# A change to a kernel

A Trainium2 kernel in Tile for eight cores. Each change is traced through the code before it is run; then its result is given, and at the end why.

## The inputs

From the reference program:

~~~python
D_MODEL = 1024
BATCH = 1
SEQ = 1024
DEPTH = 1
D_SSM = D_MODEL
SSM_GROUP = 16
N_SSM_GROUPS = D_SSM // SSM_GROUP
SSM_STATE = 64
DT_MIN = 1e-3
DT_MAX = 1e-1
D_CONV = D_MODEL
CONV_WIDTH = 31
D_FF = ((8 * D_MODEL // 3 + 127) // 128) * 128
FFN_RESIDUAL_SCALE = 0.5
D_IN_PROJ = D_SSM + 2 * D_CONV + 2 * D_MODEL
RMS_EPS = 1e-6
LN_EPS = 1e-5
kernel_name = "macaron_s5_conformer_gated_hybrid"
~~~

The reference program's inputs, by name, type and shape, before any split over the cores:

~~~text
x: bfloat16 [1, 1024, 1024]
norm_ffn1_g: bfloat16 [1, 1024]
w_ffn1_up: bfloat16 [1, 1024, 5632]
w_ffn1_down: bfloat16 [1, 2816, 1024]
norm_mix_g: bfloat16 [1, 1024]
w_in: bfloat16 [1, 1024, 5120]
ssm_a_re: bfloat16 [1, 64, 64]
ssm_a_im: bfloat16 [1, 64, 64]
ssm_log_dt: bfloat16 [1, 64]
ssm_b_re: bfloat16 [1, 64, 64, 16]
ssm_b_im: bfloat16 [1, 64, 64, 16]
ssm_c_re: bfloat16 [1, 64, 16, 64]
ssm_c_im: bfloat16 [1, 64, 16, 64]
ssm_d: bfloat16 [1, 1024]
w_ssm_glu: bfloat16 [1, 1024, 2048]
conv_dw_w: bfloat16 [1, 31, 1, 1024]
conv_dw_b: bfloat16 [1, 1024]
conv_ln_g: bfloat16 [1, 1024]
conv_ln_b: bfloat16 [1, 1024]
w_conv_pw: bfloat16 [1, 1024, 1024]
w_out: bfloat16 [1, 1024, 1024]
norm_ffn2_g: bfloat16 [1, 1024]
w_ffn2_up: bfloat16 [1, 1024, 5632]
w_ffn2_down: bfloat16 [1, 2816, 1024]
norm_final_g: bfloat16 [1024]
~~~

## The kernel

This version passes the check below. Parts that the changes do not touch are left out, as marked.

~~~python
import math
from contextlib import ExitStack
from concourse import bass, mybir
from concourse.libnrt import (
    PhysicalAddress,
    get_dma_mask_from_physical,
    logical_to_physical_core_id,
)
from concourse.masks import make_identity
BF = mybir.dt.bfloat16
F32 = mybir.dt.float32
ACT = mybir.ActivationFunctionType
OP = mybir.AluOpType
ALL = ("core_a", "core_b", "hbm")
D = 1024
DFF = 2816
HALF = DFF // 2
RMS_EPS = 1e-6
LN_EPS = 1e-5
HALVES = (slice(0, 512), slice(512, 1024))
LAST = (slice(0, 512), slice(512, 896), slice(896, 1024))
PIECES = (slice(0, 512), slice(512, 768), slice(768, 1024))
MAGIC = 12582912.0
TWO_PI = 6.283185
INV_2PI = 1.0 / (2.0 * math.pi)
C1 = 6.28125
C2 = 2.0 * math.pi - 6.28125
def input_shard_spec():
    return {
        "x": (None, ("core_a", "core_b"), None),
        "w_ffn1_down": (None, "hbm", None),
        "w_ffn2_down": (None, "hbm", None),
        "ssm_a_re": (None, ALL, None),
        "ssm_a_im": (None, ALL, None),
# ... lines 35 to 42 left out
    }
def phys_of(arm, r):
    base = arm.logical - arm.logical % 8
    return logical_to_physical_core_id(base + r, arm.node_id_4 & 1, trn_type="TRN2")
def kernel(tc, ins, outs):
    nc = tc.nc
    with (
        tc.sbuf_pool(name="ring", bufs=9) as ring,
        tc.sbuf_pool(name="const", bufs=1) as cp,
        tc.sbuf_pool(name="tmp", bufs=2) as tp,
        tc.psum_pool(name="ps", bufs=8) as pp,
    ):
        def ps(dtype=F32, n=512):
            return pp.tile([128, n], dtype, name="ps", tag="ps")
        with tc.manual_schedule():
            body(tc, nc, ins, outs[0], ring, cp, tp, ps)
def body(tc, nc, ins, out, ring, cp, tp, ps):
    V, S, G, T = nc.vector, nc.scalar, nc.gpsimd, nc.tensor
    groups = [list(range(8))]
    recv = cp.tile([128, D], F32, name="recv")
    h_all = cp.tile([128, 8, 8, 128], BF, name="h_all")
    y_all = cp.tile([128, 8, 128], BF, name="y_all")
    z_all = cp.tile([128, 8, 128], BF, name="z_all")
    x1 = cp.tile([128, D], F32, name="x1")
    junk = cp.tile([128, D], BF, name="junk")
    g1r = cp.tile([8, 128], BF, name="g1r")
    nc.sync.dma_start(out=g1r[:], in_=ins["norm_ffn1_g"][0].rearrange("(k p) -> k p", p=128))
    pid = nc.sync.partition_id()
    half = pid % 2
    xt = cp.tile([128, 2, D], BF, name="xt")
    hTp = cp.tile([128, D], BF, name="hTp")[:]
    tg = recv[:].bitcast(BF)
    xr = ins["x"][0]
    for i in range(2):
        nc.scalar.dma_start(out=xt[:, i, :], in_=xr[i * 128 : (i + 1) * 128, :])
    V.memset(junk[:, 0:512], 1.0)
    mhalf = cp.tile([128, 1], F32, name="mhalf")
    V.memset(mhalf[:], -0.5)
    dummy = cp.tile([128, 1], F32, name="dummy")
    ident = cp.tile([128, 128], BF, name="ident")
    make_identity(nc, ident[:])
    ident2 = cp.tile([128, 128], BF, name="ident2")
    V.tensor_scalar(ident2[:], ident[:], 2.0, None, op0=OP.mult)
    id32 = cp.tile([128, 32], BF, name="id32")
    V.tensor_tensor(out=id32[:], in0=ident[:, 0:32], in1=ident[:, 32:64], op=OP.add)
    V.tensor_tensor(out=id32[:], in0=id32[:], in1=ident[:, 64:96], op=OP.add)
    V.tensor_tensor(out=id32[:], in0=id32[:], in1=ident[:, 96:128], op=OP.add)
    def wtile():
        return ring.tile([128, 8 * 512], BF, name="w", tag="w")
    def cols(src2d, c0, n):
        return src2d[:, c0 if not isinstance(c0, int) else slice(c0, c0 + n)].rearrange("(k p) n -> p k n", p=128)
    def load_cols(src2d, c0, n):
        t = wtile()
        v = t[:, : 8 * n].rearrange("p (k n) -> p k n", k=8)
        nc.sync.dma_start(out=v, in_=cols(src2d, c0, n))
        return v
    def load_pair(src2d, c0, c1, n, nk):
        t = wtile()
        r = []
        for i, c in enumerate((c0, c1)):
            v = t[:, i * 8 * n : (i + 1) * 8 * n].rearrange("p (k n) -> p k n", k=8)
            for k in range(0, 8, 8 if i else nk):
                k1 = 8 if i else k + nk
                nc.sync.dma_start(out=v[:, k:k1], in_=cols(src2d[k * 128 : k1 * 128, :], c, n))
            r.append(v)
        return r
    def load_rows(src2d, k0, nk):
        t = wtile()
        v = t[:, : nk * D].rearrange("p (k n) -> p k n", k=nk)
        nc.sync.dma_start(out=v, in_=src2d[k0 * 128 : (k0 + nk) * 128, :].rearrange("(k p) n -> p k n", p=128))
        return v
# ... lines 114 to 116 left out
    sin["ldt"] = cp.tile([128, 8], BF, name="ldt")
    q.dma_start(out=sin["ldt"][:], in_=ins["ssm_log_dt"][0].partition_broadcast(128))
    arow = sin["arow"] = cp.tile([8, 4, 64], BF, name="arow")
    for i, nm in enumerate(("ssm_a_re", "ssm_a_im")):
        q.dma_start(out=arow[:, 2 * i, :], in_=ins[nm][0])
    cw = cp.tile([32, 128], BF, name="cw")
    lnr = cp.tile([24, 128], BF, name="lnr")
    nc.scalar.dma_start(out=cw[0:31, :], in_=ins["conv_dw_w"][0, :, 0, :])
    nc.scalar.dma_start(out=cw[31:32, :], in_=ins["conv_dw_b"][:, :])
    crow = sin["crow"] = cp.tile([128, 3, 64], BF, name="crow")
    S.activation(dummy[:], mhalf[:], ACT.Exp)
    hv = V.partition_id() % 2
    hpi = cp.tile([128, 1], F32, name="hpi")
    V.memset(hpi[:], math.pi / 2)
    onef = cp.tile([128, 128], F32, name="onef")
    V.memset(onef[:], 1.0)
    ones = cp.tile([128, 1], BF, name="ones")
    V.memset(ones[:], 1.0 / D)
    gate = cp.tile([1, 256], F32, name="gate")
    dummy2 = cp.tile([1, 64], F32, name="dummy2")
    def transpose_rows(src, n, nm):
        p = ps(BF, 1024)
        T.transpose(p[:, :n], src, ident[:n, :n])
        t = cp.tile([128, n], F32, name=nm)
        V.tensor_copy(t[:], p[:, :n])
        return t
    def rstd_of(parts, name):
        acc = None
        for p in parts:
            t = tp.tile([128, 1], F32, name="ms")
            if acc is None:
                V.tensor_scalar(t[:], p, 1.0 / D, RMS_EPS, op0=OP.mult, op1=OP.add)
            else:
                V.scalar_tensor_tensor(out=t[:], in0=p, scalar=1.0 / D, in1=acc[:], op0=OP.mult, op1=OP.add)
            acc = t
        r = cp.tile([128, 1], F32, name=name)
        G.tensor_tensor(out=r[:], in0=acc[:], in1=mhalf[:], op=OP.pow)
        return r
    def residual_norm(x, base, scale, psums, gb, name, hout, pieces=PIECES):
        xg = tp.tile([128, 512], F32, name="xg", tag="t2")
        sums, accs = [], []
        def mean(i):
            t = tp.tile([128, 1], F32, name="ms")
            if i:
                V.scalar_tensor_tensor(out=t[:], in0=sums[i][:], scalar=1.0 / D, in1=accs[-1][:], op0=OP.mult, op1=OP.add)
            else:
                V.tensor_scalar(t[:], sums[i][:], 1.0 / D, RMS_EPS, op0=OP.mult, op1=OP.add)
            accs.append(t)
        for i, (p, sl) in enumerate(zip(psums, pieces)):
            V.scalar_tensor_tensor(out=x[:, sl], in0=p[:, : sl.stop - sl.start], scalar=scale, in1=base[:, sl], op0=OP.mult, op1=OP.add)
            s1 = tp.tile([128, 1], F32, name="ss")
            S.activation(junk[:, sl], x[:, sl], ACT.Square, accum_out=s1[:])
            if i < 2:
                cs = slice(i * 512, i * 512 + 256)
                G.tensor_tensor(out=xg[:, i * 256 : (i + 1) * 256], in0=x[:, cs], in1=gb[:, cs], op=OP.mult)
            sums.append(s1)
            if i:
                mean(i - 1)
        r = cp.tile([128, 1], F32, name="rstd" + name)
        sd = tp.tile([128, 1], F32, name="ms")
        S.activation(sd[:], sums[2][:], ACT.Sqrt, scale=1.0 / D, bias=accs[-1][:])
        V.reciprocal(r[:], sd[:])
        for c in range(4):
            cs = slice(c * 256, (c + 1) * 256)
            if c % 2:
                V.scalar_tensor_tensor(out=hout[:, cs], in0=x[:, cs], scalar=r[:], in1=gb[:, cs], op0=OP.mult, op1=OP.mult)
            else:
                S.activation(hout[:, cs], xg[:, c * 128 : c * 128 + 256], ACT.Copy, scale=r[:])
    def transposed(src, dst):
        for h in range(2):
            p = ps(BF, 1024)
            for k in range(4):
                T.transpose(p[:, k * 128 : (k + 1) * 128], src[:, (h * 4 + k) * 128 : (h * 4 + k + 1) * 128], ident[:])
            o = dst[:, h * 4 : h * 4 + 4, :].rearrange("p k t -> p (k t)")
            if h:
                V.tensor_copy(o, p[:, :512])
            else:
                S.copy(o, p[:, :512])
    def to_partner(cc, src, dst, sem):
        for arm in tc.SwitchCoreId([mybir.EngineType.Pool], n=128):
            pd = phys_of(arm, arm.logical % 8 ^ 1)
            pa_ = PhysicalAddress.from_phys(pd)
            assert get_dma_mask_from_physical(arm.pa.phys, pd) == 0xFFFF
            cc.remote_dma_fused([
                bass.RemoteDMATransfer(
                    dma_engine_mask=0xFFFF,
                    srcs=[src],
                    dsts=[bass.Dst(dst(arm.logical) if callable(dst) else dst, rid=pa_.rid, pnc=pa_.pnc, write_sem=sem.sem)],
                )
            ])
    def rms_bcast(wp, dgr):
        p = ps()
        T.matmul(p[:, 0:256], lhsT=onef[:], rhs=dgr[:].rearrange("p a t -> p (a t)"), start=True, stop=True)
        rbc = wp.tile([128, 256], F32, name="rbc")
        V.tensor_copy(rbc[:], p[:, 0:256])
        return rbc
    def ffn_up(wu, hx, split, lead, rms, late, more=None, loaded=None):
        steps = []
        def load(c0):
            n = min(256, HALF - c0)
            steps.append((c0, n, load_pair(wu, bass.ds(half * HALF + c0, n), bass.ds(half * HALF + (DFF + c0), n), n, 4 if c0 == 0 else 8)))
        cuts = list(range(0, HALF, 256))
        for c0 in cuts[:3]:
            load(c0)
            if loaded:
                loaded(c0 // 256)
        def mms(ps2, step, toks):
            for p, wt in zip(ps2, step[2]):
                for tok in toks:
                    for i in range(step[1] // 128):
                        for k in range(8):
                            if tok is None:
                                o, r = p[:, i * 256 : (i + 1) * 256], hx[:, :, k, :]
                            else:
                                o, r = p[:, i * 256 + tok * 128 : i * 256 + (tok + 1) * 128], hx[:, tok, k, :]
                            T.matmul(o, lhsT=wt[:, k, i * 128 : (i + 1) * 128], rhs=r, start=k == 0, stop=k == 7)
        pending = []
        def finish_late():
            dsts, w, a, b = pending.pop(0)
            tok = lambda x, ts: x[:, : w * 256].rearrange("p (a t) -> p a t", a=w)[:, :, ts]
            for o, ts in dsts:
                V.tensor_tensor(out=o, in0=tok(a, ts), in1=tok(b, ts), op=OP.mult)
        def finish(ps2, step):
            w = step[1] // 128
            m = w * 256
            rb = rbc[:].unsqueeze(1).to_broadcast([128, w, 256])
            tok = lambda a: a.rearrange("p (a t) -> p a t", a=w)
            gt = tp.tile([128, 512], F32, name="gt", tag="t1")
            sg = tp.tile([128, 512], F32, name="sg", tag="t0")
            sr = tp.tile([128, 512], F32, name="sr", tag="t2")
# ... lines 247 to 254 left out
        first = [(ps(), ps()) for st in steps[: max(split, 1)]]
        def part(i, ks):
            for k in ks:
                for ps2, st in zip(first, steps):
                    for p, wt in zip(ps2, st[2]):
                        T.matmul(p[:, i * 256 : i * 256 + 128], lhsT=wt[:, k, i * 128 : (i + 1) * 128], rhs=hx[:, 0, k, :], start=k == 0, stop=k == 7)
        if split:
# ... lines 262 to 268 left out
            more()
            for c0 in cuts[3:]:
                load(c0)
            for ps2, st in zip(first, steps):
                mms(ps2, st, (1,))
        else:
            for c0 in cuts[3:]:
                load(c0)
            mms(first[0], steps[0], (0, 1))
        for st in steps[len(first) : lead]:
            first.append((ps(), ps()))
            mms(first[-1], st, (None,))
        rbc = rms()
        dst, hook = late()
        for ps2, st in zip(first, steps):
            finish(ps2, st)
        for st in steps[len(first) :]:
            ps2 = (ps(), ps())
            mms(ps2, st, (None,))
            finish(ps2, st)
        finish_late()
        yield
    def ffn_down(gT, wd, tok, pieces, cuts=(0, 11)):
        r = [ps() for sl in pieces]
        for k0, k1 in zip(cuts, cuts[1:]):
            for p, sl in zip(r, pieces):
                for k in range(k0, k1):
                    T.matmul(p[:, : sl.stop - sl.start], lhsT=gT(k)[:, tok * 128 : (tok + 1) * 128], rhs=wd[k // 4][:, k % 4, sl], start=k == 0, stop=k == 10)
        return r
    cc1 = tc.collective(replica_groups=groups, shared_outs=[recv[:], h_all[:], y_all[:], z_all[:], hTp], sems=6)
    wbs = ExitStack()
    with cc1 as cc:
        sems = cc.sems
        with tc.sbuf_pool(name="wa", bufs=1, reuse_waits="tile") as wp:
            h1T = wp.tile([128, 2, 8, 128], BF, name="h1T", tag="h1T")
            junk2 = wp.tile([128, D], BF, name="junk2", tag="sx")
            gen = ssm_constants(nc, sin, cp, wp, tp, ps, ident, hpi, ssm)
            p = ps()
            def warm(n):
                for i in range(n):
                    T.matmul(p[:], lhsT=junk[:, 0:128], rhs=junk[:, 0:512], start=True, stop=True)
            warm(6)
            g1c = transpose_rows(g1r[:], 8, "g1c")
            for i in range(2):
                pa, pb = ps(), ps()
                for k in range(8):
                    p = (pb if k // 4 else pa)[:, k % 4 * 128 : (k % 4 + 1) * 128]
                    T.matmul(p, lhsT=xt[:, i, k * 128 : (k + 1) * 128], rhs=ident[:], start=True, stop=True)
                for k in range(4):
                    S.activation(h1T[:, i, k, :], pa[:, k * 128 : (k + 1) * 128], ACT.Copy, scale=g1c[:, k : k + 1])
                V.tensor_tensor(
                    out=h1T[:, i, 4:8, :],
                    in0=pb[:].rearrange("p (k t) -> p k t", k=4),
                    in1=g1c[:, 4:8].unsqueeze(2).to_broadcast([128, 4, 128]),
                    op=OP.mult,
                )
            next(gen)
            cw4 = wp.tile([32, 4, 4, 32], BF, name="cw4")
            V.tensor_copy(cw4[:], cw[:].rearrange("k (b c) -> k b c", b=4).unsqueeze(2).to_broadcast([32, 4, 4, 32]))
            ssq = []
            for i in range(2):
                ss = tp.tile([128, 1], F32, name="ss")
                if i:
                    V.scalar_tensor_tensor(out=junk[:], in0=xt[:, i, :], scalar=1.0, in1=xt[:, i, :], op0=OP.mult, op1=OP.mult, accum_out=ss[:])
                else:
                    S.activation(junk2[:], xt[:, i, :], ACT.Square, accum_out=ss[:])
                ssq.append(ss)
            dsk = sin["dsk"] = wp.tile([128, 8, 16], BF, name="dsk")
            q.dma_start(out=dsk[:].rearrange("i g o -> i (g o)"), in_=ins["ssm_d"][0].partition_broadcast(128))
            sin["b"] = [wp.tile([128, 8, 16], BF, name="bA"), wp.tile([128, 8, 16], BF, name="bB")]
            def small_loads(step):
                if step == 1:
                    for i, nm in enumerate(("ssm_c_re", "ssm_c_im", "ssm_c_re")):
                        nc.sync.dma_start(out=crow[:, i, :], in_=ins[nm][0].rearrange("g o s -> (g o) s"))
                if step == 2:
                    with nc.allow_non_contiguous_dma(reason="small parameter"):
                        for t, nms in zip(sin["b"], (("ssm_b_re", "ssm_b_im"), ("ssm_b_im", "ssm_b_re"))):
                            for i, nm in enumerate(nms):
                                nc.sync.dma_start(out=t[i * 64 : (i + 1) * 64], in_=ins[nm][0].rearrange("g s i -> s g i"))
# ... lines 348 to 350 left out
            dgr1 = cp.tile([128, 2, 128], F32, name="dgr1", tag="dgr")
            for i, nm in enumerate(("conv_ln_g", "conv_ln_b", "norm_ffn2_g")):
                q.dma_start(out=lnr[i * 8 : i * 8 + 8, :], in_=rows8(nm))
            wcol = cp.tile([128, 4, 36], BF, name="wcol")
            cb4 = cp.tile([128, 4], F32, name="cb4")
            def taps():
                p = ps(BF, 1024)
                for b in range(4):
                    T.transpose(p[:, b * 32 : (b + 1) * 32], cw4[:, b].rearrange("k r c -> k (r c)"), ident[:32, :32])
                pv = p[:, :128].rearrange("p (b k) -> p b k", b=4)
                G.memset(wcol[:], 0.0)
                for r in range(4):
                    sl = slice(32 * r, 32 * r + 32)
                    S.copy(wcol[sl, :, r + 2 : r + 33], pv[sl, :, 0:31])
                S.copy(cb4[:], pv[:, :, 31])
            def rms1():
                for i in range(2):
                    V.tensor_scalar(dgr1[:, i, :], ident[:], rst[i][:], None, op0=OP.mult)
                r = rms_bcast(wp, dgr1)
                taps()
                next(gen)
                return r
            gmb = cp.tile([128, D], BF, name="gmb", tag="gb")
            def hook(i):
                if i == 3:
                    q.dma_start(out=gmb[:], in_=ins["norm_mix_g"][0].partition_broadcast(128))
                if i == 0:
                    next(gen)
                if i < 4:
                    next(gen)
            g1t = [wp.tile([128, 2 if i < 5 else 1, 256], BF, name="g1t%d" % i) for i in range(6)]
            g1T = lambda k: g1t[k // 2][:, k % 2, :]
            def g1_dst(a, w):
                t = g1t[a // 2]
                return [(t[:, :w, bass.ds(hv * 128, 128)], slice(0, 128)), (t[:, :w, bass.ds(128 - hv * 128, 128)], slice(128, 256))]
            for _ in ffn_up(ins["w_ffn1_up"][0], h1T, 0, 1, rms1, lambda: (g1_dst, hook), None, small_loads):
                pass
            wd = [load_rows(ins["w_ffn1_down"][0], k0, min(4, 11 - k0)) for k0 in (0, 4, 8)]
            win = ins["w_in"][0]
            gate_cols = lambda c: load_cols(win, bass.ds(half * D + (3 * D + c * 512), 512), 512)
            wgate = [gate_cols(0)]
            for i in range(2):
                next(gen)
            S.activation(dummy[:], onef[:, 0:1], ACT.Sqrt)
            pa, pb = ffn_down(g1T, wd, 1, HALVES, (0, 8, 11))
            send = wp.tile([128, D], F32, name="send", tag="sx")
            for sl, p in zip(HALVES, (pa, pb)):
                S.activation(send[:, sl], p[:], ACT.Copy, scale=0.5)
            to_partner(cc, send[:], recv[:], sems[0])
            G.memset(gate[:, 0:64], 0.0)
            V.tensor_copy(x1[:], xt[:].rearrange("p a d -> p (a d)")[:, bass.ds(hv * D, D)])
            cc.wait_inc(sems[0], 16, acquire=[recv[:]])
            nc.sync.dma_start(out=dummy2[:], in_=gate[:, 0:64])
            wgate.append(gate_cols(1))
            wuv = wtile()[:, : 8 * 384].rearrange("p (k s n) -> p k s n", k=8, s=3)
            for s in (0, 2, 1):
                nc.sync.dma_start(out=wuv[:, :, s, :], in_=win[:, bass.ds(pid * 128 + s * D, 128)].rearrange("(k p) n -> p k n", p=128))
            wgl = ins["w_ssm_glu"][0]
            wglu = []
            def later_weights():
                nc.sync.dma_start(out=dummy2[:], in_=gate[:, 64:128])
                wglu.extend([load_cols(wgl, o, 512) for o in (D, 0, D + 512, 512)])
            pcs = ffn_down(g1T, wd, 0, PIECES)
            for sl, eng in zip(HALVES, (V, G)):
                eng.tensor_tensor(out=x1[:, sl], in0=recv[:, sl], in1=x1[:, sl], op=OP.add)
            hb = cp.tile([128, D], BF, name="hb", tag="hb")
            residual_norm(x1, x1, 0.5, pcs, gmb, "m", hb)
            next(gen)
            hT = cp.tile([128, 8, 128], BF, name="hT")
            transposed(hb, hT)
            to_partner(cc, hT[:].rearrange("p k t -> p (k t)"), hTp, sems[4])
            inc = cc.remote_dma_broadcast_einops(
                h_all[:].rearrange("p r k t -> p r (k t)"), hT[:].rearrange("p k t -> p (k t)"), remote_sem=sems[1], repeat="R p f -> S p R f"
            )
            G.memset(gate[:, 64:128], 0.0)
            later_weights()
            next(gen)
            dgw = cp.tile([128, 4, 36, 32], BF, name="dgw")
            def dgw_block(b):
                G.tensor_tensor(
                    out=dgw[:, b],
                    in0=id32[:].unsqueeze(1).to_broadcast([128, 36, 32]),
                    in1=wcol[:, b].unsqueeze(2).to_broadcast([128, 36, 32]),
                    op=OP.mult,
                )
            dgw_block(0)
            cc.wait_inc(sems[4], 16, acquire=[hTp])
            dgw_block(1)
            cc.wait_inc(sems[1], inc, acquire=[h_all[:]])
            dgw_block(2)
            dgw_block(3)
        wp = wbs.enter_context(tc.sbuf_pool(name="wb", bufs=1, reuse_waits="tile"))
        tgs = [wp.tile([128, D], BF, name="tg%d" % i) for i in range(2)]
        for src, t in zip((hT[:], hTp.rearrange("p (k t) -> p k t", k=8)), tgs):
            for c in range(2):
                p = ps()
                for k in range(8):
                    T.matmul(p[:], lhsT=src[:, k, :], rhs=wgate[c][:, k, :], start=k == 0, stop=k == 7)
                S.activation(t[:, c * 512 : (c + 1) * 512], p[:], ACT.Tanh, scale=0.5)
        nc.sync.dma_start(out=tg[:, bass.ds(half * D, D)], in_=tgs[0][:])
        to_partner(cc, tgs[1][:], lambda r: tg[:, r % 2 * D : (r % 2 + 1) * D], sems[5])
        lnc = transpose_rows(lnr[:], 24, "lnc")
        S.activation(dummy[:], mhalf[:], ACT.Gelu_apprx_tanh)
        zb = wp.tile([128, 4, 256], BF, name="zb")
        z4 = wp.tile([128, 4, 264], BF, name="z4")
        wc = wp.tile([128, 8, 129], BF, name="wc")
        ws = wp.tile([128, 8, 129], BF, name="ws")
# ... lines 458 to 460 left out
        u = wp.tile([128, 8, 8, 16], BF, name="u", tag="c2")
        uT = wp.tile([128, 128, 8], BF, name="uT", tag="d2")
        U = wp.tile([128, 8, 128], BF, name="U", tag="e2")
        def project(p, s, h, k0=0, k1=8):
            for k in range(k0, k1):
                T.matmul(p[:], lhsT=wuv[:, k, s, :], rhs=h_all[:, h * 4 : h * 4 + 4, k, :], start=k == 0, stop=k == 7)
        def gate_in(h, pg, pv):
            th = tp.tile([128, 512], F32, name="th", tag="t0")
            S.activation(th[:], pg[:], ACT.Tanh, scale=0.5)
            yield
            V.scalar_tensor_tensor(
# ... lines 472 to 479 left out
        def phase_copies(h, eng):
            for b in range(4):
                for r in range(4):
                    o = z4[32 * (3 - r) : 32 * (3 - r) + 32, b, 8 + h * 128 : 8 + (h + 1) * 128]
                    eng(o, zb[32 * b : 32 * b + 32, r, h * 128 : (h + 1) * 128])
# ... lines 485 to 513 left out
        zsc = wp.tile([128, 8, 128], F32, name="zsc", tag="a4")
        wsc = wp.tile([128, 8, 128], F32, name="wsc", tag="b4")
# ... lines 516 to 526 left out
        def rotate(h):
            gs = halves[h]
            t1 = tp.tile([128, 512], F32, name="t1")
            t2 = tp.tile([128, 512], F32, name="t2", tag="t2")
            V.tensor_tensor(out=t1[:], in0=pV[h][0][:], in1=fl(ssm["cos"][:, gs]), op=OP.mult)
            V.tensor_tensor(out=t2[:], in0=pV[h][1][:], in1=fl(ssm["sin"][:, gs]), op=OP.mult)
            G.tensor_tensor(out=fl(zsc[:, gs]), in0=t1[:], in1=t2[:], op=OP.add)
        def scan(h):
            gs = halves[h]
            V.tensor_tensor_scan(out=fl(wsc[:, gs]), data0=fl(ssm["dec"][:, gs]), data1=fl(zsc[:, gs]), initial=0.0, op0=OP.mult, op1=OP.add)
        def unrotate(h, t, m, eng):
            gs = halves[h]
            eng.tensor_tensor(out=t[:, gs, 1:129], in0=wsc[:, gs], in1=ssm[m][:, gs], op=OP.mult)
# ... lines 540 to 558 left out
        zc4 = wp.tile([128, 4, 256], BF, name="zc4")
        zc = wp.tile([128, 8, 4, 32], BF, name="zc")
        def conv(b):
            p = ps()
            for e in range(9):
                T.matmul(
                    p[:, 0:256],
                    lhsT=dgw[:, b, 4 * e : 4 * e + 4, :].rearrange("p r c -> p (r c)"),
                    rhs=z4[:, b, e : e + 256],
                    start=e == 0,
                    stop=e == 8,
                )
            V.tensor_scalar(zc4[:, b, :], p[:, 0:256], 0.5, cb4[:, b : b + 1], op0=OP.mult, op1=OP.add)
            for r in range(4):
                o = zc[32 * b : 32 * b + 32, :, 3 - r, :]
                i = zc4[32 * r : 32 * r + 32, b, :].rearrange("p (s t) -> p s t", s=8)
                (V.tensor_copy, V.tensor_copy, S.copy, G.tensor_copy)[r](o, i)
        yg = wp.tile([128, 8, 8, 16], BF, name="yg")
        yT = wp.tile([128, 8, 16, 8], BF, name="yT")
        def ssm_out(h):
            p = ps()
            for g4 in range(4):
                g = h * 4 + g4
                o = p[:, g4 * 128 : (g4 + 1) * 128]
                T.matmul(o, lhsT=U[:, g, :], rhs=ssm["T"][:, g, :], start=True, stop=False)
                T.matmul(o, lhsT=wc[:, g, 0:128], rhs=ssm["C"][:, g, :], start=False, stop=False)
                T.matmul(o, lhsT=ws[:, g, 0:128], rhs=ssm["Cx"][:, g, :], start=False, stop=True)
            S.activation(yg[:, :, h * 4 : h * 4 + 4, :], p[:].rearrange("c (g j o) -> c j g o", g=4, j=8), ACT.Gelu_apprx_tanh)
# ... lines 587 to 590 left out
        for j in range(8):
            T.transpose(yp[:, j * 128 : (j + 1) * 128], yg[:, j].rearrange("c g o -> c (g o)"), ident[:])
        for jh in range(2):
            o = yT[:, :, :, jh * 4 : jh * 4 + 4].rearrange("p r c j -> p j (r c)")
            i = yp[:, jh * 512 : jh * 512 + 512].rearrange("p (j c) -> p j c", j=4)
            if jh:
                V.tensor_copy(o, i)
            else:
                S.copy(o, i)
        inc_y = cc.remote_dma_broadcast_einops(y_all[:], yT[:].rearrange("p r c j -> p r (c j)"), remote_sem=sems[2], rearrange="R p S f -> S p R f")
        conv(1)
        conv(2)
        conv(3)
        S.activation(dummy[:], mhalf[:], ACT.Silu)
        inc_z = cc.remote_dma_broadcast_einops(z_all[:], zc[:].rearrange("p s r t -> p s (r t)"), remote_sem=sems[3], rearrange="R p S f -> S p R f")
        G.memset(gate[:, 128:192], 0.0)
        cc.wait_inc(sems[5], 16, acquire=[recv[:]])
        cc.wait_inc(sems[2], inc_y, acquire=[y_all[:]])
        cc.wait_inc(sems[3], inc_z, acquire=[z_all[:]])
    f_all = h_all[:].rearrange("p r k t -> p r (k t)")
    h2T = cp.tile([128, 2, 8, 128], BF, name="h2T", tag="xt")
    dg2 = cp.tile([128, 2, 128], F32, name="dg2")
    with tc.collective(replica_groups=groups, shared_outs=[h_all[:], h2T[:, 1], dg2[:, 1, :], recv[:]], sems=7) as cc:
        sems = cc.sems
        with wbs:
            def ln_stats():
                z2 = wp.tile([128, 8, 128], BF, name="z2", tag="c2")
                V.tensor_tensor(out=z2[:], in0=z_all[:], in1=z_all[:], op=OP.mult)
                pm = ps()
                for i, src in enumerate((z_all, z2)):
                    for k in range(8):
                        T.matmul(pm[:, i : i + 1], lhsT=src[:, k, :], rhs=ones[:], start=k == 0, stop=k == 7)
                mu = wp.tile([128, 2], F32, name="mu")
                V.tensor_copy(mu[:], pm[:, 0:2])
                var = wp.tile([128, 1], F32, name="var")
                V.tensor_tensor(out=var[:], in0=mu[:, 0:1], in1=mu[:, 0:1], op=OP.mult)
                V.tensor_tensor(out=var[:], in0=mu[:, 1:2], in1=var[:], op=OP.subtract)
                V.tensor_scalar(var[:], var[:], 0.0, LN_EPS, op0=OP.max, op1=OP.add)
                rs = wp.tile([128, 1], F32, name="rs")
                G.tensor_tensor(out=rs[:], in0=var[:], in1=mhalf[:], op=OP.pow)
                dgr = cp.tile([128, 2, 128], F32, name="dgr", tag="dgr")
                V.tensor_scalar(dgr[:, 0, :], ident[:], mu[:, 0:1], None, op0=OP.mult)
                V.tensor_scalar(dgr[:, 1, :], ident[:], rs[:], None, op0=OP.mult)
                return dgr
            zn = wp.tile([128, 8, 128], F32, name="zn", tag="b4")
            zm = wp.tile([128, 8, 128], F32, name="zm", tag="a4")
            zs = wp.tile([128, 8, 128], BF, name="zs", tag="d2")
            def layer_norm(dgr):
                pb = ps()
                T.matmul(pb[:, 0:256], lhsT=onef[:], rhs=dgr[:].rearrange("p a t -> p (a t)"), start=True, stop=True)
                bc = lambda a: a.unsqueeze(1).to_broadcast([128, 4, 128])
                for h in range(2):
                    ks = slice(h * 4, h * 4 + 4)
                    V.tensor_tensor(out=zm[:, ks], in0=z_all[:, ks], in1=bc(pb[:, 0:128]), op=OP.subtract)
                    V.tensor_tensor(out=zn[:, ks], in0=zm[:, ks], in1=bc(pb[:, 128:256]), op=OP.mult)
                    for k in range(h * 4, h * 4 + 4):
                        S.activation(
                            zs[:, k, :].rearrange("p (t r) -> p r t", r=4),
                            zn[:, k, :].rearrange("p (r t) -> p r t", r=4),
                            ACT.Silu,
                            scale=lnc[:, k : k + 1],
                            bias=lnc[:, 8 + k : 9 + k],
                        )
            ya = wp.tile([128, D], BF, name="ya")
# ... lines 655 to 657 left out
            def glu(i):
                p = ps()
                for k in range(8):
                    T.matmul(p[:], lhsT=y_all[:, k, :], rhs=wglu[i][:, k, :], start=k == 0, stop=k == 7)
                return p
            def glu_gate(pg):
                th = tp.tile([128, 512], F32, name="th", tag="t0")
                S.activation(th[:], pg[:], ACT.Tanh, scale=0.5)
                return th
            def glu_out(c, th, pv):
                cs = slice(c * 512, (c + 1) * 512)
                t1 = tp.tile([128, 512], F32, name="t1")
                V.scalar_tensor_tensor(out=t1[:], in0=th[:], scalar=1.0, in1=pv[:], op0=OP.add, op1=OP.mult)
                V.scalar_tensor_tensor(out=ya[:, cs], in0=tg[:, cs], scalar=1.0, in1=t1[:], op0=OP.add, op1=OP.mult)
# ... lines 672 to 678 left out
            yb = wp.tile([128, D], BF, name="yb", tag="e2")
            mT = wp.tile([128, 8, 128], BF, name="mT")
            pp2 = [ps() for sl in PIECES]
            def pointwise(c, kh):
                sl = PIECES[c]
                a = sl.start % 512
                for k in range(kh * 4, kh * 4 + 4):
                    T.matmul(pp2[c][:, : sl.stop - sl.start], lhsT=zs[:, k, :], rhs=wpw[sl.start // 512][:, k, a : a + sl.stop - sl.start], start=k == 0, stop=k == 7)
            def mix(c):
                sl = PIECES[c]
                V.scalar_tensor_tensor(out=yb[:, sl], in0=tg[:, D + sl.start : D + sl.stop], scalar=1.0, in1=pp2[c][:, : sl.stop - sl.start], op0=OP.add, op1=OP.mult)
            def mix_T(c):
                k0, k1 = PIECES[c].start // 128, PIECES[c].stop // 128
                p = ps()
                for k in range(k0, k1):
                    ks = slice(k * 128, (k + 1) * 128)
                    o = p[:, (k - k0) * 128 : (k - k0 + 1) * 128]
                    T.matmul(o, lhsT=ya[:, ks], rhs=ident[:], start=True, stop=False)
                    T.matmul(o, lhsT=yb[:, ks], rhs=ident2[:], start=False, stop=True)
                o = mT[:, k0:k1, :].rearrange("p k t -> p (k t)")
                (S.copy if c == 0 else V.tensor_copy)(o, p[:, : (k1 - k0) * 128])
# ... lines 700 to 709 left out
            po = [ps(), ps()]
            def out_proj(kh, c, ks=None):
                for k in ks or range(kh * 4, kh * 4 + 4):
                    T.matmul(po[c][:], lhsT=mT[:, k, :], rhs=wo[c][:, k, :], start=k == 0, stop=k == 7)
# ... lines 714 to 717 left out
            x2b = cp.tile([128, D], BF, name="x2b", tag="hb")
            ss = []
            pt = [ps(BF, 1024), ps(BF, 1024)]
            def x2(c):
                sl = slice(c * 256, c * 256 + 256)
                a = c % 2 * 256
                V.scalar_tensor_tensor(out=x2b[:, sl], in0=po[c // 2][:, a : a + 256], scalar=0.25, in1=x1[:, sl], op0=OP.mult, op1=OP.add)
            def x2_T(c):
# ... lines 726 to 728 left out
                if c == 3:
                    V.tensor_tensor(
                        out=h2T[:, 0, 6:8, :],
                        in0=p.rearrange("p (k t) -> p k t", k=2),
                        in1=lnc[:, 22:24].unsqueeze(2).to_broadcast([128, 2, 128]),
                        op=OP.mult,
                    )
                else:
                    for k in range(2):
                        S.activation(h2T[:, 0, c * 2 + k, :], p[:, k * 128 : (k + 1) * 128], ACT.Copy, scale=lnc[:, 16 + c * 2 + k : 17 + c * 2 + k])
            def square(i):
                s1 = tp.tile([128, 1], F32, name="ss")
                S.activation(junk[:, HALVES[i]], x2b[:, HALVES[i]], ACT.Square, accum_out=s1[:])
                ss.append(s1[:])
            x2(0)
            x2(1)
# ... lines 745 to 747 left out
            x2_T(1)
            late2 = {}
            up2 = ffn_up(ins["w_ffn2_up"][0], h2T, 2, 2, lambda: rms_bcast(late2["wp"], dg2), lambda: (late2["dst"], lambda i: None), lambda: nc.sync.dma_start(out=dummy2[:], in_=gate[:, 192:256]))
            next(up2)
            x2(2)
# ... lines 753 to 758 left out
            next(up2)
            to_partner(cc, h2T[:, 0].rearrange("p k t -> p (k t)"), h2T[:, 1].rearrange("p k t -> p (k t)"), sems[0])
            G.memset(gate[:, 192:256], 0.0)
            for i, p in enumerate(po):
                sl = slice(i * 512, (i + 1) * 512)
                V.scalar_tensor_tensor(out=x1[:, sl], in0=p[:], scalar=0.25, in1=x1[:, sl], op0=OP.mult, op1=OP.add)
            r2 = rstd_of(ss, "rstdf")
            V.tensor_scalar(dg2[:, 0, :], ident[:], r2[:], None, op0=OP.mult)
            to_partner(cc, dg2[:, 0, :], dg2[:, 1, :], sems[1])
            gfb = cp.tile([128, D], BF, name="gfb", tag="gb")
            q.dma_start(out=gfb[:], in_=ins["norm_final_g"][:].partition_broadcast(128))
            cc.wait_inc(sems[0], 16, acquire=[h2T[:, 1]])
            cc.wait_inc(sems[1], 16, acquire=[dg2[:, 1, :]])
        with tc.sbuf_pool(name="wc", bufs=1, reuse_waits="tile") as wp:
            g2T = wp.tile([128, 11, 256], BF, name="g2T")
            late2.update(wp=wp, dst=lambda a, w: [(g2T[:, a : a + w, :], slice(0, 256))])
            next(up2)
            S.activation(dummy[:], onef[:, 0:1], ACT.Sqrt)
            nc.sync.dma_start(out=dummy2[:], in_=dg2[0:1, 1, 0:64])
            wd = [load_rows(ins["w_ffn2_down"][0], k0, min(4, 11 - k0)) for k0 in (0, 4, 8)]
            pa, pb = ffn_down(lambda k: g2T[:, k, :], wd, 1, HALVES)
            send = wp.tile([128, D], F32, name="send")
            S.copy(send[:, 0:512], pa[:])
            V.tensor_copy(send[:, 512:1024], pb[:])
            to_partner(cc, send[:], recv[:], sems[2])
            cc.wait_inc(sems[2], 16, acquire=[recv[:]])
            pcs = ffn_down(lambda k: g2T[:, k, :], wd, 0, LAST)
            V.scalar_tensor_tensor(out=x1[:], in0=recv[:], scalar=0.5, in1=x1[:], op0=OP.mult, op1=OP.add)
            fo = wp.tile([128, D], BF, name="fo")
            residual_norm(x1, x1, 0.5, pcs, gfb, "z", fo, LAST)
            orow = out[0].rearrange("(r p) d -> p r d", p=128)
            nc.sync.dma_start(out=orow[:, 0, :], in_=fo[:])
            cuts = [slice(i * 256, (i + 1) * 256) for i in range(4)]
            for i, cs in enumerate(cuts):
                for arm in tc.SwitchCoreId([mybir.EngineType.Pool], n=128):
                    me = arm.logical % 8
                    if me and i == 0:
                        pd = phys_of(arm, 0)
                        pa_ = PhysicalAddress.from_phys(pd)
                        m = get_dma_mask_from_physical(arm.pa.phys, pd)
                        for c, sem in zip(cuts, sems[3:]):
                            cc.remote_dma_fused([
                                bass.RemoteDMATransfer(
                                    dma_engine_mask=m,
                                    srcs=[fo[:, c]],
                                    dsts=[bass.Dst(f_all[:, me, c], rid=pa_.rid, pnc=pa_.pnc, write_sem=sem.sem)],
                                )
                            ])
                    elif me == 0:
                        n = sum(bin(get_dma_mask_from_physical(phys_of(arm, r), arm.pa.phys)).count("1") for r in range(1, 8))
                        cc.wait_inc(sems[3 + i], n, acquire=[f_all[:, :, cs]])
                nc.sync.dma_start(out=orow[:, 1:8, cs], in_=f_all[:, 1:8, cs])
def ssm_constants(nc, sin, cp, wp, tp, ps, ident, hpi, res):
    V, S, G, T = nc.vector, nc.scalar, nc.gpsimd, nc.tensor
    n = [0]
    def small(shape, dtype=F32, pool=None):
        n[0] += 1
        return (pool or wp).tile(shape, dtype, name="sc%d" % n[0])
    mul = lambda o, a, b: V.tensor_tensor(out=o, in0=a, in1=b, op=OP.mult)
    add = lambda o, a, b: V.tensor_tensor(out=o, in0=a, in1=b, op=OP.add)
    sub = lambda o, a, b: V.tensor_tensor(out=o, in0=a, in1=b, op=OP.subtract)
    arow, ldt = sin["arow"], sin["ldt"]
    dt = small([128, 8])
# ... lines 822 to 829 left out
    NP = 17
# ... lines 831 to 838 left out
    V.tensor_copy(kf[:], ki[:])
    kb = kf[:].unsqueeze(2).to_broadcast([128, NP, 8])
    lam = small([128, 8])
    mul(lam[:], dt[:], ar)
    pl = small([128, NP, 8])
    mul(pl[:], kb, lam[:].unsqueeze(1).to_broadcast([128, NP, 8]))
    mag = small([128, NP, 8])
    S.activation(mag[:], pl[:], ACT.Exp)
# ... lines 847 to 853 left out
    V.scalar_tensor_tensor(out=red[:], in0=rn[:], scalar=-C1, in1=th[:], op0=OP.mult, op1=OP.add)
    V.scalar_tensor_tensor(out=red[:], in0=rn[:], scalar=-C2, in1=red[:], op0=OP.mult, op1=OP.add)
# ... lines 856 to 863 left out
    yield
    def sincos(x, shape, eng, st, ct):
        t = small(shape)
        eng.tensor_scalar(t[:], x, MAGIC, MAGIC, op0=OP.add, op1=OP.subtract)
        eng.tensor_tensor(out=x, in0=x, in1=t[:], op=OP.subtract)
        S.activation(st, x, ACT.Sin, scale=TWO_PI)
        V.scalar_tensor_tensor(out=t[:], in0=x, scalar=-1.0, in1=x, op0=OP.mult, op1=OP.max)
        S.activation(ct, t[:], ACT.Sin, scale=-TWO_PI, bias=hpi[:])
    sn = small([128, NP, 8])
    cs = small([128, NP, 8])
# ... lines 874 to 896 left out
    ph = wp.tile([128, 8, 128], F32, name="ph", tag="sx")
    res["cos"] = small([128, 8, 128], F32, cp)
    turn = res["sin"] = small([128, 8, 128], F32, cp)
    def phases(gs):
        for g in gs:
            S.activation(ph[:, g], cf[:], ACT.Copy, scale=f8[:, g : g + 1])
            S.activation(turn[:, g], cf[:], ACT.Identity, scale=f8[:, g : g + 1], bias=magic[:])
# ... lines 904 to 928 left out
    def pw(a, j0, nj):
        return a[:, j0 : j0 + nj, :].rearrange("p j g -> p g j").unsqueeze(3).to_broadcast([128, 8, nj, 16])
    def vv(a, nj):
        return a[:].unsqueeze(2).to_broadcast([128, 8, nj, 16])
    def begin(p1, x, p2, y, j0, nj):
        w1 = wp.tile([128, 8, 9, 16], F32, name="w1", tag="w1")
        w2 = wp.tile([128, 8, 9, 16], F32, name="w2", tag="w2")
        G.tensor_tensor(out=w2[:, :, :nj], in0=pw(p2, j0, nj), in1=vv(y, nj), op=OP.mult)
        mul(w1[:, :, :nj], pw(p1, j0, nj), vv(x, nj))
        return w1[:, :, :nj], w2[:, :, :nj]
# ... lines 939 to 959 left out
    V.scalar_tensor_tensor(out=turn[:], in0=turn[:], scalar=MAGIC, in1=ph[:], op0=OP.subtract, op1=OP.subtract)
# ... lines 961 to 986 left out
    for nm, src in (("B", Bs), ("Bx", Bxs)):
# ... lines 988 to 1005 left out
~~~

## The check

Each version is built for the chip and then run in the instruction-level simulator with its race detector on. The run must end, and the outputs must be finite and agree with the reference within bounds. A version can fail by a data race, a semaphore race, a deadlock, NaN or inf, wrong values, a read of memory that it has not written, or a refusal by the build. The simulator fills memory that was never written with NaN and refuses most reads of bytes that still belong to an earlier tile. Tile gives a tile its slot at its first write; tiles of one tag take their slots in the order in which the code first writes them, while other ready work may be reordered; a deadlock over slots is found when the kernel is built.

## Change 1, to the kernel above

~~~diff
--- before.py
+++ after.py
@@ -18,7 +18,8 @@
 RMS_EPS = 1e-6
 LN_EPS = 1e-5
 HALVES = (slice(0, 512), slice(512, 1024))
-LAST = (slice(0, 512), slice(512, 896), slice(896, 1024))
+HC = 512
+LAST = (slice(0, 384), slice(384, 512))
 PIECES = (slice(0, 512), slice(512, 768), slice(768, 1024))
 MAGIC = 12582912.0
 TWO_PI = 6.283185
@@ -60,7 +61,9 @@
     V, S, G, T = nc.vector, nc.scalar, nc.gpsimd, nc.tensor
     groups = [list(range(8))]
     recv = cp.tile([128, D], F32, name="recv")
-    h_all = cp.tile([128, 8, 8, 128], BF, name="h_all")
+    hbuf = cp.tile([128, 8, 2 * (HC + 4)], BF, name="hbuf")
+    h_all = hbuf[:, :, 0:D].rearrange("p r (k t) -> p r k t", k=8)
+    f_all = hbuf[:].rearrange("p r (s c) -> p r s c", s=2)
     y_all = cp.tile([128, 8, 128], BF, name="y_all")
     z_all = cp.tile([128, 8, 128], BF, name="z_all")
     x1 = cp.tile([128, D], F32, name="x1")
@@ -200,7 +203,7 @@
             cc.remote_dma_fused([
                 bass.RemoteDMATransfer(
                     dma_engine_mask=0xFFFF,
-                    srcs=[src],
+                    srcs=[src(arm.logical) if callable(src) else src],
                     dsts=[bass.Dst(dst(arm.logical) if callable(dst) else dst, rid=pa_.rid, pnc=pa_.pnc, write_sem=sem.sem)],
                 )
             ])
@@ -295,7 +298,7 @@
                 for k in range(k0, k1):
                     T.matmul(p[:, : sl.stop - sl.start], lhsT=gT(k)[:, tok * 128 : (tok + 1) * 128], rhs=wd[k // 4][:, k % 4, sl], start=k == 0, stop=k == 10)
         return r
-    cc1 = tc.collective(replica_groups=groups, shared_outs=[recv[:], h_all[:], y_all[:], z_all[:], hTp], sems=6)
+    cc1 = tc.collective(replica_groups=groups, shared_outs=[recv[:], hbuf[:], y_all[:], z_all[:], hTp], sems=6)
     wbs = ExitStack()
     with cc1 as cc:
         sems = cc.sems
@@ -420,7 +423,7 @@
             transposed(hb, hT)
             to_partner(cc, hT[:].rearrange("p k t -> p (k t)"), hTp, sems[4])
             inc = cc.remote_dma_broadcast_einops(
-                h_all[:].rearrange("p r k t -> p r (k t)"), hT[:].rearrange("p k t -> p (k t)"), remote_sem=sems[1], repeat="R p f -> S p R f"
+                hbuf[:, :, 0:D], hT[:].rearrange("p k t -> p (k t)"), remote_sem=sems[1], repeat="R p f -> S p R f"
             )
             G.memset(gate[:, 64:128], 0.0)
             later_weights()
@@ -436,7 +439,7 @@
             dgw_block(0)
             cc.wait_inc(sems[4], 16, acquire=[hTp])
             dgw_block(1)
-            cc.wait_inc(sems[1], inc, acquire=[h_all[:]])
+            cc.wait_inc(sems[1], inc, acquire=[hbuf[:]])
             dgw_block(2)
             dgw_block(3)
         wp = wbs.enter_context(tc.sbuf_pool(name="wb", bufs=1, reuse_waits="tile"))
@@ -597,6 +600,7 @@
                 V.tensor_copy(o, i)
             else:
                 S.copy(o, i)
+        G.memset(f_all[:, 1:8, :, HC - 4 : HC + 4], 0.0)
         inc_y = cc.remote_dma_broadcast_einops(y_all[:], yT[:].rearrange("p r c j -> p r (c j)"), remote_sem=sems[2], rearrange="R p S f -> S p R f")
         conv(1)
         conv(2)
@@ -607,10 +611,10 @@
         cc.wait_inc(sems[5], 16, acquire=[recv[:]])
         cc.wait_inc(sems[2], inc_y, acquire=[y_all[:]])
         cc.wait_inc(sems[3], inc_z, acquire=[z_all[:]])
-    f_all = h_all[:].rearrange("p r k t -> p r (k t)")
+    xp = z_all[:].rearrange("p r t -> p (r t)").bitcast(F32)
     h2T = cp.tile([128, 2, 8, 128], BF, name="h2T", tag="xt")
     dg2 = cp.tile([128, 2, 128], F32, name="dg2")
-    with tc.collective(replica_groups=groups, shared_outs=[h_all[:], h2T[:, 1], dg2[:, 1, :], recv[:]], sems=7) as cc:
+    with tc.collective(replica_groups=groups, shared_outs=[hbuf[:, 1:8, :], h2T[:, 1], dg2[:, 1, :], recv[:], xp], sems=7) as cc:
         sems = cc.sems
         with wbs:
             def ln_stats():
@@ -765,49 +769,106 @@
             r2 = rstd_of(ss, "rstdf")
             V.tensor_scalar(dg2[:, 0, :], ident[:], r2[:], None, op0=OP.mult)
             to_partner(cc, dg2[:, 0, :], dg2[:, 1, :], sems[1])
-            gfb = cp.tile([128, D], BF, name="gfb", tag="gb")
-            q.dma_start(out=gfb[:], in_=ins["norm_final_g"][:].partition_broadcast(128))
             cc.wait_inc(sems[0], 16, acquire=[h2T[:, 1]])
             cc.wait_inc(sems[1], 16, acquire=[dg2[:, 1, :]])
+            def half_cols(r, other):
+                o = (r + other) % 2 * HC
+                return slice(o, o + HC)
+            G.tensor_copy(dummy2[:], dg2[0:1, 1, 0:64])
+            to_partner(cc, lambda r: x1[:, half_cols(r, 1)], xp, sems[4])
+            cc.wait_inc(sems[4], 16, acquire=[xp])
         with tc.sbuf_pool(name="wc", bufs=1, reuse_waits="tile") as wp:
-            g2T = wp.tile([128, 11, 256], BF, name="g2T")
-            late2.update(wp=wp, dst=lambda a, w: [(g2T[:, a : a + w, :], slice(0, 256))])
+            g2t = [wp.tile([128, 2 if i < 5 else 1, 256], BF, name="g2t%d" % i) for i in range(6)]
+            def g2_dst(a, w):
+                t = g2t[a // 2]
+                return [(t[:, :w, bass.ds(hv * 128, 128)], slice(0, 128)), (t[:, :w, bass.ds(128 - hv * 128, 128)], slice(128, 256))]
+            late2.update(wp=wp, dst=g2_dst)
             next(up2)
             S.activation(dummy[:], onef[:, 0:1], ACT.Sqrt)
+            gfb = cp.tile([128, D], BF, name="gfb", tag="gb")
             nc.sync.dma_start(out=dummy2[:], in_=dg2[0:1, 1, 0:64])
-            wd = [load_rows(ins["w_ffn2_down"][0], k0, min(4, 11 - k0)) for k0 in (0, 4, 8)]
-            pa, pb = ffn_down(lambda k: g2T[:, k, :], wd, 1, HALVES)
-            send = wp.tile([128, D], F32, name="send")
-            S.copy(send[:, 0:512], pa[:])
-            V.tensor_copy(send[:, 512:1024], pb[:])
-            to_partner(cc, send[:], recv[:], sems[2])
-            cc.wait_inc(sems[2], 16, acquire=[recv[:]])
-            pcs = ffn_down(lambda k: g2T[:, k, :], wd, 0, LAST)
-            V.scalar_tensor_tensor(out=x1[:], in0=recv[:], scalar=0.5, in1=x1[:], op0=OP.mult, op1=OP.add)
-            fo = wp.tile([128, D], BF, name="fo")
-            residual_norm(x1, x1, 0.5, pcs, gfb, "z", fo, LAST)
-            orow = out[0].rearrange("(r p) d -> p r d", p=128)
-            nc.sync.dma_start(out=orow[:, 0, :], in_=fo[:])
-            cuts = [slice(i * 256, (i + 1) * 256) for i in range(4)]
-            for i, cs in enumerate(cuts):
+            wd = [wtile()[:, : nk * D].rearrange("p (k n) -> p k n", k=nk) for nk in (4, 4, 3)]
+            for other in (1, 0):
+                for i, v in enumerate(wd):
+                    nk = v.shape[1]
+                    c = bass.ds(HC - half * HC, HC) if other else bass.ds(half * HC, HC)
+                    nc.sync.dma_start(
+                        out=v[:, :, other * HC : (other + 1) * HC],
+                        in_=ins["w_ffn2_down"][0][i * 512 : i * 512 + nk * 128, c].rearrange("(k p) n -> p k n", p=128),
+                    )
+            nc.sync.dma_start(out=gfb[:, 0:HC], in_=ins["norm_final_g"][bass.ds(half * HC, HC)].partition_broadcast(128))
+            xs = wp.tile([128, 2, HC], F32, name="xs")
+            xf = xs[:].rearrange("p s c -> p (s c)")
+            V.tensor_copy(xf[:, bass.ds(hv * HC, HC)], x1[:, bass.ds(hv * HC, HC)])
+            V.tensor_copy(xf[:, bass.ds(HC - hv * HC, HC)], xp)
+            def down(p, st, sl, ks):
+                for k in ks:
+                    T.matmul(p[:, : sl.stop - sl.start], lhsT=g2t[k // 2][:, k % 2, st * 128 : (st + 1) * 128], rhs=wd[k // 4][:, k % 4, sl], start=k == 0, stop=k == 10)
+            send = wp.tile([128, 2, HC], F32, name="send")
+            pso = [ps(), ps()]
+            rest = slice(HC, 2 * HC)
+            for ks in (range(8), range(8, 11)):
+                for st in range(2):
+                    down(pso[st], st, rest, ks)
+            for st in range(2):
+                S.activation(send[:, st], pso[st][:], ACT.Copy, scale=0.5)
+                to_partner(cc, send[:, st], recv[:, st * HC : (st + 1) * HC], sems[2 + st])
+            def own(st):
+                pq = []
+                for sl in LAST:
+                    pq.append(ps())
+                    down(pq[-1], st, sl, range(11))
+                cc.wait_inc(sems[2 + st], 16, acquire=[recv[:, st * HC : (st + 1) * HC]])
+                V.tensor_tensor(out=xs[:, st], in0=recv[:, st * HC : (st + 1) * HC], in1=xs[:, st], op=OP.add)
+                for i, (p, sl) in enumerate(zip(pq, LAST)):
+                    V.scalar_tensor_tensor(out=xs[:, st, sl], in0=p[:, : sl.stop - sl.start], scalar=0.5, in1=xs[:, st, sl], op0=OP.mult, op1=OP.add)
+                    S.activation(junk[:, sl], xs[:, st, sl], ACT.Square, accum_out=f_all[:, 0, st, HC + 2 * i : HC + 2 * i + 2].bitcast(F32))
+                    V.tensor_tensor(out=f_all[:, 0, st, sl], in0=xs[:, st, sl], in1=gfb[:, sl], op=OP.mult)
+            def gather(send_st, wait_st):
                 for arm in tc.SwitchCoreId([mybir.EngineType.Pool], n=128):
                     me = arm.logical % 8
-                    if me and i == 0:
+                    if me and send_st is not None:
                         pd = phys_of(arm, 0)
                         pa_ = PhysicalAddress.from_phys(pd)
-                        m = get_dma_mask_from_physical(arm.pa.phys, pd)
-                        for c, sem in zip(cuts, sems[3:]):
-                            cc.remote_dma_fused([
-                                bass.RemoteDMATransfer(
-                                    dma_engine_mask=m,
-                                    srcs=[fo[:, c]],
-                                    dsts=[bass.Dst(f_all[:, me, c], rid=pa_.rid, pnc=pa_.pnc, write_sem=sem.sem)],
-                                )
-                            ])
-                    elif me == 0:
+                        cc.remote_dma_fused([
+                            bass.RemoteDMATransfer(
+                                dma_engine_mask=get_dma_mask_from_physical(arm.pa.phys, pd),
+                                srcs=[f_all[:, 0, send_st, :].bitcast(F32)],
+                                dsts=[bass.Dst(f_all[:, me, send_st, :].bitcast(F32), rid=pa_.rid, pnc=pa_.pnc, write_sem=sems[5 + send_st].sem)],
+                            )
+                        ])
+                    elif me == 0 and wait_st is not None:
                         n = sum(bin(get_dma_mask_from_physical(phys_of(arm, r), arm.pa.phys)).count("1") for r in range(1, 8))
-                        cc.wait_inc(sems[3 + i], n, acquire=[f_all[:, :, cs]])
-                nc.sync.dma_start(out=orow[:, 1:8, cs], in_=f_all[:, 1:8, cs])
+                        cc.wait_inc(sems[5 + wait_st], n, acquire=[f_all[:, 1:8, wait_st, :]])
+            orow = out[0].rearrange("(q s t) (h c) -> t q s h c", s=2, t=128, h=2)
+            def result(st):
+                ss = f_all[:, :, st, HC : HC + 4].bitcast(F32)
+                s8 = wp.tile([128, 8], F32, name="s8", tag="s8")
+                V.tensor_tensor(out=s8[:].unsqueeze(2), in0=ss[:, :, 0:1], in1=ss[:, :, 1:2], op=OP.add)
+                s2 = s8[:].rearrange("p (q h) -> p q h", h=2)
+                s4 = wp.tile([128, 4], F32, name="s4", tag="s4")
+                V.tensor_tensor(out=s4[:].unsqueeze(2), in0=s2[:, :, 0:1], in1=s2[:, :, 1:2], op=OP.add)
+                sd = wp.tile([128, 4], F32, name="sd", tag="sd")
+                S.activation(sd[:], s4[:], ACT.Sqrt, scale=1.0 / D, bias=epst[:])
+                r = wp.tile([128, 4], F32, name="r4", tag="r4")
+                V.reciprocal(r[:], sd[:])
+                for q4 in range(4):
+                    o = f_all[:, 2 * q4 : 2 * q4 + 2, st, 0:HC]
+                    if q4 == 2:
+                        S.activation(o, o, ACT.Copy, scale=r[:, q4 : q4 + 1])
+                    else:
+                        V.tensor_scalar(o, o, r[:, q4 : q4 + 1], None, op0=OP.mult)
+                for q4 in (0, 1, 3, 2):
+                    nc.sync.dma_start(out=orow[:, q4, st], in_=f_all[:, 2 * q4 : 2 * q4 + 2, st, 0:HC])
+            epst = wp.tile([128, 1], F32, name="epst")
+            V.memset(epst[:], RMS_EPS)
+            own(0)
+            gather(0, None)
+            own(1)
+            gather(1, 0)
+            result(0)
+            gather(None, 1)
+            result(1)
 def ssm_constants(nc, sin, cp, wp, tp, ps, ident, hpi, res):
     V, S, G, T = nc.vector, nc.scalar, nc.gpsimd, nc.tensor
     n = [0]
~~~

### Trace

1. The diff, hunk by hunk.
- `HC = 512`; `LAST` becomes two pieces of 384 and 128.
- `hbuf` [128, 8, 1032] bf16 replaces `h_all`; `h_all` (columns 0..1023 of each row) and `f_all` [128, 8, 2, 516] are views of it.
- `to_partner` accepts a callable source.
- cc1's `shared_outs`, the broadcast and the acquire name `hbuf`.
- A Pool memset of `f_all[:, 1:8, :, 508:516]`.
- `xp` is `z_all` seen as F32 [128, 512], shared in the second collective; row 0 of `hbuf` is no longer shared there.
- A swap of `x1` halves on `sems[4]`.
- The tail: `g2t`, `wd` split by columns, `xs`, `send`, `own`, `gather`, `result`; `sems[2]`, `[3]`, `[5]`, `[6]`; tags s8, s4, sd, r4.

2. Shapes of `hbuf`. A row is 2*(512+4) = 1032 elements. `0:D` splits as 8 x 128 and the whole row as 2 x 516. The broadcast writes `hbuf[:, :, 0:D]`, 1024 contiguous elements per row. Growth is 8*8*2 = 128 bytes per partition, so no space sum is formed.

3. Does the memset destroy live `h_all` data? Part s=0 covers columns 508..515, which are h data; part s=1 covers 516+508 = 1024 to 1031, the pad. The readers of `h_all` are `project`'s matmuls, which feed u, `U` and `z4`. The memset stands after the `yT` copies, which need `U` through `ssm_out`; `conv(1)` follows and reads `z4`. The calls of `project` are in lines left out. Reads traced earlier are tracked as a write-after-read on the same tile, so Pool waits for PE. The peers' writes were already counted in full by `cc.wait_inc(sems[1], inc, acquire=[hbuf[:]])`. Closed as far as the printed lines go.

4. `xp` overlays `z_all`, which is still read inside the second collective by `ln_stats` and `layer_norm`. Can the partner's write land before these reads? The sender first executes `cc.wait_inc(sems[1], 16, acquire=[dg2[:, 1, :]])` on Pool, then `G.tensor_copy(dummy2[:], dg2[0:1, 1, 0:64])`, then the transfer. The receiver sent that `dg2` from `r2`, which comes from `ss`, the squares of `x2b`, `po`, `mT`, `pp2`, `zs`, and so from `zm` and the statistics. Every read of `z_all` (DVE `z2`, PE sums, DVE subtract) feeds that chain and is finished before `dg2` leaves. The Trainium skill's DMA page says the full increment of 16 means that all data landed, and 16 is awaited. The overlay is ordered across cores.

5. Columns of the swap. Core r sends `x1[:, half_cols(r, 1)]`: an even core sends 512..1023, an odd core 0..511, which are the partner's columns. Source and target are both F32 [128, 512]. `xf[:, hv*512]` takes the core's own token half and own columns; `xf[:, 512 - hv*512]` takes `xp`. So `xs[:, st]` holds token half st in own columns. `x1` is final before the send and is never rewritten.

6. `g2t`. `g2_dst` has the shape of `g1_dst`: own tokens go to slot hv, partner tokens to slot 1-hv. Chunks start at a = 0, 2, .. 10, giving tiles 0..5, the last with w=1 in a tile of one. `finish_late` writes with V, and hv is V's register. How `finish` passes a and w is partly left out.

7. `wd`. For `other=1`, `HC - half * HC` fetches the partner's columns into 512..1023; `other=0` fetches own columns into 0..511. Rows per tile are 0..511, 512..1023 and 1024..1407, which is 11*128 = 1408, the local half under `"w_ffn2_down": (None, "hbm", None)`. Three ring slots are taken as before, first written in order 0, 1, 2. `gfb[:, 0:HC]` receives the core's own columns, and only 0:512 is read.

8. PSUM. `pso` uses two banks; each runs k 0..7 then 8..10 with start at 0 and stop at 10, one group per bank. `own` adds two tiles per call: six in all, against eight. The `send[:, st]` copies read finished banks.

9. Arithmetic of `own`. The partner's partial arrives already scaled by 0.5, and the core's own gets `scalar=0.5`. The squares of 384 and 128 columns land in F32 at elements 512..513 and 514..515, byte offset 1024 within the half: 4-byte aligned, because 1032 and 2064 bytes are multiples of 4. Every element of `f_all[:, 0, st, :]` is written before the send: 512 values and 2 sums.

10. Semaphores. `sems=7` gives indices 0..6: h2T, dg2, recv halves 2 and 3, xp 4, gather 5 and 6. Each `to_partner` mask of 0xFFFF gives 16, from one sender. `sems[5]` and `[6]` each collect the seven popcounts and wait for the total n. No semaphore is used twice.

11. Deadlock? Pool order is: send both recv halves, wait 2, gather 0, wait 3, then gather 1 (senders) or wait 5 (core 0), then wait 6. Both partners send before waiting, and in the gather senders never wait for core 0. No cycle.

12. Is `recv` still being read as `tg` when the partner writes it? The send derives from `g2t`, scaled through `rbc` from the received `dg2`, which the receiver sent only after its `tg` reads had passed through `ya` and `yb`. Ordered.

13. `result` runs on all cores. On cores 1..7, rows 1..7 hold old h data, and the memset zeroed the sums (512..515 and 1028..1031) and the otherwise unwritten 1024..1027. The root is then of at least eps, so the reciprocal is at most about 1000: finite, no unwritten read. On core 0 those rows arrived under n.

14. `result` multiplies in place. On a sender, `q4 = 0` rewrites row 0 while the gather transfer may still read it. Is that ordered? The send is an instruction Tile traces with `srcs=[f_all[:, 0, send_st, :]...]`, and Tile makes the waits for a later write of a tracked source. How it learns that the remote transfer has finished reading is not printed. The `send` tile in pool wa relies on the same tracking when wb takes its bytes. This remains the main residual risk.

15. In-place operands coincide exactly, so VectorE's split over two ports does no harm. On core 0, result(0) touches s=0 while late arrivals touch s=1: disjoint bytes.

16. Output map: `(q s t) (h c)` puts row 2q+h, half s at token 256q+128s+t, columns 512h. Old row r at 128r agrees, and the pair sum over h spans all 1024 columns.

17. Weighing. No certain fault was found. The riskiest new access is the remote write into `z_all`, closed by the `dg2` wait ahead of it on Pool; the in-place scaling over a transfer's source comes second. The forecast is a pass.

Verdict before the run: it passes the check (chance of passing: 77 in 100).

### Result

The version passed the check.

## Why change 1 passed

A near version failed with a data race:

~~~text
concourse.bass_interp.WorkerRaceCondition: Worker process crashed during simulation: 1 (exit code 1), 4 (exit code 1), 6 (exit code 1), 7 (exit code 1)
Worker 1 raised bass_rust.RaceCondition: Multi-core race on z_all_111: prior op issued by core 0, current op issued by core 1 (detected on core 0)
WRITE(z_all_111) without proper synchronization with prior op READ(z_all_111) which is core 0 PE instruction #1160, but this WRITE is only synchronized with core 0 PE instructions through #1127.
Prior Instruction I-4165 :  PE Ldweights wait:S[DMAHOSTGEN2_88]>=32 in=[dt.bfloat16@z_all_111_set:[[1024, 128], [1, 128]]] tile_size=(128, 128) tile_position=(0, 0)  layer=timed_kernel
[cut]
~~~

From that version to this one:

~~~diff
--- before.py
+++ after.py
@@ -601,4 +601,5 @@
             else:
                 S.copy(o, i)
+        G.memset(f_all[:, 1:8, :, HC - 4 : HC + 4], 0.0)
         inc_y = cc.remote_dma_broadcast_einops(y_all[:], yT[:].rearrange("p r c j -> p r (c j)"), remote_sem=sems[2], rearrange="R p S f -> S p R f")
         conv(1)
@@ -774,4 +775,5 @@
                 o = (r + other) % 2 * HC
                 return slice(o, o + HC)
+            G.tensor_copy(dummy2[:], dg2[0:1, 1, 0:64])
             to_partner(cc, lambda r: x1[:, half_cols(r, 1)], xp, sems[4])
             cc.wait_inc(sems[4], 16, acquire=[xp])
@@ -832,6 +834,6 @@
                             bass.RemoteDMATransfer(
                                 dma_engine_mask=get_dma_mask_from_physical(arm.pa.phys, pd),
-                                srcs=[f_all[:, 0, send_st, :]],
-                                dsts=[bass.Dst(f_all[:, me, send_st, :], rid=pa_.rid, pnc=pa_.pnc, write_sem=sems[5 + send_st].sem)],
+                                srcs=[f_all[:, 0, send_st, :].bitcast(F32)],
+                                dsts=[bass.Dst(f_all[:, me, send_st, :].bitcast(F32), rid=pa_.rid, pnc=pa_.pnc, write_sem=sems[5 + send_st].sem)],
                             )
                         ])
~~~

The weak place is `xp`, a view of `z_all`: the partner's `to_partner(cc, lambda r: x1[:, half_cols(r, 1)], xp, sems[4])` overwrites it, while `ln_stats` reads it through PE with `lhsT=src[:, k, :]`. The writer must know that the other core's reads are over. That knowledge arrives with `dg2`, whose chain runs through `r2`, `ss`, `po` and `zs` back to those reads. But `cc.wait_inc(sems[1], 16, acquire=[dg2[:, 1, :]])` executes nothing by default; up to the send of `x1`, only accesses of the acquired buffer wait for its count. `x1` and `xp` are not that buffer. The added `G.tensor_copy(dummy2[:], dg2[0:1, 1, 0:64])` reads it, so Pool waits for the count before it reaches the send.

The near version lacks this line; its other two differences touch only `hbuf`, through `f_all`. Its message names that pair: core 1's write against core 0's READ of `z_all_111`, PE instruction #1160, a Ldweights, with synchronization only through #1127. The rule comes from the tools' settled behaviour of `wait_inc`; the message shows the missing order.

The wait behind the copy sits on Pool, which also issues the send; that this order suffices is shown by the passing run in the simulator only.

On a chip. No chip run of this version is shown, and a pass in the simulator leaves that open.

The trace in hindsight. Step 4 decided it and quoted the copy, but as one item in a Pool sequence. It says "The sender first executes `cc.wait_inc(sems[1]". That call executes nothing; the copy alone waits. Step 11 makes the same error: "Pool order is: send both recv halves, wait 2, gather 0, wait 3". Those waits are not Pool instructions; readers of `recv` and `f_all` carry them. Step 17 is false in "closed by the `dg2` wait ahead of it on Pool", if that means `wait_inc`; the copy closes it. Steps 3 and 6 rested partly on left-out lines. The pass settles, in the simulator, step 14's doubt about scaling row 0 after its send, and step 3's memset order.

To carry over. When a remote write is aimed at a buffer that the peer still reads inside the open collective, find an instruction that accesses the buffer acquired by `wait_inc` and that the send must follow, because it stands ahead of it on the issuing engine or feeds it; by default the declaration alone does not hold the send back.
